# A change to a kernel

A Trainium2 kernel in Tile for eight cores. Each change is traced through the code before it is run; then its result is given, and at the end why.

## The inputs

From the reference program:

~~~python
D_MODEL = 1024
BATCH = 1
SEQ = 1024
DEPTH = 1
ATT_HEADS = 8
ATT_HEAD_DIM = 64
ATT_WIDTH = ATT_HEADS * ATT_HEAD_DIM
Q_BLOCK = 128
FORGET_BIAS_CENTER = 2.0
GM_GROUPS = 4
GM_GROUP_DIM = 128
GM_WIDTH = GM_GROUPS * GM_GROUP_DIM
GM_CHUNK = 128
PEER_HEADS = 8
PEER_KEY_DIM = 256
PEER_HALF = PEER_KEY_DIM // 2
N_KEYS = 128
N_EXPERTS = N_KEYS * N_KEYS
PEER_TOPK = 16
PEER_TOK_BLOCK = 128
IN_COLS = 3 * ATT_WIDTH + ATT_HEADS + 2 * GM_WIDTH + 2 * D_MODEL
SPLIT_POINTS = (ATT_WIDTH, 2 * ATT_WIDTH, 3 * ATT_WIDTH, 3 * ATT_WIDTH + ATT_HEADS,
                3 * ATT_WIDTH + ATT_HEADS + 2 * GM_WIDTH,
                3 * ATT_WIDTH + ATT_HEADS + 2 * GM_WIDTH + D_MODEL)
EPS = 1e-6
kernel_name = "fox_gmlp_peer_adaln_hybrid"
_drawn_inputs = setup_float32
def setup_float32(seed: int = 0) -> dict:
    key = jax.random.key(0)
    ks = jax.random.split(key, 20)
    nrm = jax.random.normal
    L, D = DEPTH, D_MODEL
    return {
        "x": nrm(ks[0], (BATCH, SEQ, D), jnp.float32),
        "c": nrm(ks[1], (BATCH, D), jnp.float32),
        "w_mod": nrm(ks[2], (L, D, 6 * D), jnp.float32) * (0.5 * D ** -0.5),
        "b_mod": nrm(ks[3], (L, 6 * D), jnp.float32) * 0.02,
        "norm1_g": 1.0 + 0.05 * nrm(ks[4], (L, D), jnp.float32),
        "w_in": nrm(ks[5], (L, D, IN_COLS), jnp.float32) * D ** -0.5,
        "b_forget": FORGET_BIAS_CENTER + 0.5 * nrm(ks[6], (L, ATT_HEADS), jnp.float32),
        "ln_v_g": 1.0 + 0.05 * nrm(ks[7], (L, GM_WIDTH), jnp.float32),
        "w_spatial": nrm(ks[8], (L, GM_GROUPS, GM_CHUNK, GM_CHUNK), jnp.float32) * GM_CHUNK ** -0.5,
        "b_spatial": 1.0 + 0.1 * nrm(ks[9], (L, GM_GROUPS, GM_CHUNK), jnp.float32),
        "w_branch_a": nrm(ks[10], (L, ATT_WIDTH, D), jnp.float32) * ATT_WIDTH ** -0.5,
        "w_branch_b": nrm(ks[11], (L, GM_WIDTH, D), jnp.float32) * GM_WIDTH ** -0.5,
        "w_out": nrm(ks[12], (L, D, D), jnp.float32) * D ** -0.5,
        "norm2_g": 1.0 + 0.05 * nrm(ks[13], (L, D), jnp.float32),
        "w_query": nrm(ks[14], (L, D, PEER_HEADS * PEER_KEY_DIM), jnp.float32) * D ** -0.5,
        "sub_keys": nrm(ks[15], (L, PEER_HEADS, 2, N_KEYS, PEER_HALF), jnp.float32) * PEER_HALF ** -0.5,
        "expert_u": nrm(ks[16], (L, N_EXPERTS, D), jnp.float32) * D ** -0.5,
        "expert_v": nrm(ks[17], (L, N_EXPERTS, D), jnp.float32) * PEER_HEADS ** -0.5,
        "final_g": 1.0 + 0.05 * nrm(ks[18], (D,), jnp.float32),
    }
def setup_float32(seed=0):
    import zlib
    import numpy as np
    out = dict(_drawn_inputs(seed))
    spreads = {}
    factors = {'b_mod': 3.358,
     'norm1_g': 4.522,
     'b_forget': 2.716,
     'ln_v_g': 8.0,
     'b_spatial': 4.318,
     'norm2_g': 14.066}
    for name, (base, spread) in spreads.items():
        noise = np.random.default_rng([zlib.crc32(name.encode()), seed]).standard_normal(out[name].shape)
        drawn = base * np.exp(spread * noise) if base else spread * noise
        out[name] = __import__('jax').numpy.asarray(drawn.astype(out[name].dtype))
    for name, factor in factors.items():
        out[name] = (out[name] * factor).astype(out[name].dtype)
    return out
def setup_inputs():
    return {k: jnp.asarray(v).astype(jnp.bfloat16) for k, v in setup_float32(0).items()}
~~~

## The kernel

This version passes the check below. Parts that the changes do not touch are left out, as marked.

~~~python
import numpy as np
import ml_dtypes
import concourse.bass as bass
from concourse import mybir
AF = mybir.ActivationFunctionType
OP = mybir.AluOpType
AX = mybir.AxisListType
F32 = mybir.dt.float32
BF16 = mybir.dt.bfloat16
I32 = mybir.dt.int32
U16 = mybir.dt.uint16
PS = bass.MemoryType.PSUM
GROUPS = [list(range(8))]
EPS = 1e-6
CORES = ("core_a", "core_b", "hbm")
TC = 16
def input_shard_spec():
    return {
        "w_mod": (None, None, CORES),
        "b_mod": (None, CORES),
        "b_forget": (None, CORES),
        "expert_u": (None, CORES, None),
        "expert_v": (None, CORES, None),
    }
def _consts():
    bf = ml_dtypes.bfloat16
    ident = np.eye(128, dtype=np.float32)
    tri = np.triu(np.ones((128, 128), np.float32))
    neg = np.where(np.arange(128)[None, :] > np.arange(128)[:, None], -1e30, 0.0).astype(np.float32)
    mask = np.zeros((112, 8), np.float32)
    for r in range(24):
# ... lines 32 to 34 left out
    iota = np.tile(np.arange(128, dtype=np.int32), (128, 1))
    iob = np.repeat(np.arange(128, dtype=np.float32), TC)[None, :]
    return dict(
        identb=ident.astype(bf), identf=ident, tri=tri, neg=neg.astype(bf), negt=neg.T.astype(bf),
        mask=mask, iota=iota, iob=iob.astype(bf),
    )
def kernel(tc, ins, outs):
    nc = tc.nc
    out = outs[0]
    V, A, T, G, S = nc.vector, nc.scalar, nc.tensor, nc.gpsimd, nc.sync
    KB = 1024
    pid = nc.sync.partition_id()
    cd = {k: nc.inline_tensor(np.ascontiguousarray(v), name="k_" + k) for k, v in _consts().items()}
    with (
        tc.tile_pool(name="m", bufs=1) as m,
        tc.tile_pool(name="sm", bufs=1) as sm,
        tc.tile_pool(name="psum", bufs=1, space=PS) as psum,
    ):
        def at(kb, shape, dt, name, bufs=1):
            return m.tile(shape, dt, name=name, tag=name, offset=int(kb * KB), bufs=bufs)
        def ps1(shape, dt=F32, name="ps1"):
            return psum.tile(shape, dt, name=name, tag="b1", bufs=4)
        def ps2(shape, dt=F32, name="ps2"):
            return psum.tile(shape, dt, name=name, tag="b2", bufs=2)
        identb = sm.tile([128, 128], BF16, name="identb")
        identf = sm.tile([128, 128], F32, name="identf")
        iota = sm.tile([128, 128], I32, name="iota")
        mod_cols = sm.tile([128, 48], F32, name="mod_cols")
        ng = sm.tile([128, 2, 8], BF16, name="ng")
        mhalf = sm.tile([128, 1], F32, name="mhalf")
        epst = sm.tile([128, 1], F32, name="epst")
        c_sb = sm.tile([128, 8], BF16, name="c_sb")
        bfor = sm.tile([128, 1], BF16, name="bfor")
        mask8 = sm.tile([112, 8], F32, name="mask8")
        tiles = (tc, ins, out, nc, pid, cd, at, ps1, ps2, m, sm)
        with tc.manual_schedule():
            _body(*tiles, identb, identf, iota, mod_cols, ng, mhalf, epst, c_sb, bfor, mask8)
def _body(tc, ins, out, nc, pid, cd, at, ps1, ps2, m, sm, identb, identf, iota, mod_cols, ng, mhalf, epst, c_sb, bfor,
          mask8):
    V, A, T, G, S = nc.vector, nc.scalar, nc.tensor, nc.gpsimd, nc.sync
    KB = 1024
    A.preload_act_table_set("natural_log_exp_and_others")
    S.dma_start(out=c_sb[:], in_=ins["c"][0, :].rearrange("(p k) -> p k", p=128))
    w_mod = at(90, [128, 8, 768], BF16, "w_mod")
    wmd = ins["w_mod"][0].rearrange("(p k) m -> p k m", p=128)
    S.dma_start(out=w_mod[:, 0:4], in_=wmd[:, 0:4])
    S.dma_start(out=w_mod[:, 4:8], in_=wmd[:, 4:8])
    b_mod = at(50, [1, 768], BF16, "b_mod")
    S.dma_start(out=b_mod[:], in_=ins["b_mod"][:, :])
    S.dma_start(out=identb[:], in_=cd["identb"][:, :])
    def ring(name):
        return m.tile([128, 1024], BF16, name=name, tag="ring", offset=122 * KB, bufs=8)
    xs = []
    wall = at(146, [128, 8, 577], BF16, "wall")
    w_in = ins["w_in"][0].rearrange("(k p) c -> p k c", p=128)
    def xload(b):
        xt = ring("xt")
        S.dma_start(out=xt[:], in_=ins["x"][0, b * 128:(b + 1) * 128, :])
        xs.append(xt)
    def wload(c0, c1, src):
        S.dma_start(out=wall[:, :, c0:c1], in_=w_in[:, :, bass.ds(src, c1 - c0)])
    for b in range(4):
        xload(b)
    wload(128, 192, pid * 64 + 1024)
    wload(192, 193, pid + 1536)
    wload(0, 64, pid * 64)
    wload(64, 128, pid * 64 + 512)
    for b in range(4, 8):
        xload(b)
    wload(193, 321, pid * 128 + 1544)
    for w, nm in enumerate(("norm1_g", "norm2_g")):
        A.dma_start(out=ng[:, w, :], in_=ins[nm][0, :].rearrange("(k p) -> p k", p=128))
    A.dma_start(out=bfor[:], in_=ins["b_forget"][0:1, 0:1].broadcast_to([128, 1]))
    A.dma_start(out=identf[:], in_=cd["identf"][:, :])
    tri = at(6, [128, 128], F32, "tri")
    neg = at(4, [128, 128], BF16, "neg")
    negt = at(4.25, [128, 128], BF16, "negt")
    lng = at(6.5, [128, 512], BF16, "lng")
    wsp = at(7.5, [128, 4, 128], BF16, "wsp")
    bsp = at(8.5, [128, 4, 128], BF16, "bsp")
    S.dma_start(out=mask8[:], in_=cd["mask"][:, :])
    S.dma_start(out=tri[:], in_=cd["tri"][:, :])
    S.dma_start(out=neg[:], in_=cd["neg"][:, :])
    S.dma_start(out=negt[:], in_=cd["negt"][:, :])
    wload(321, 449, pid * 128 + 2568)
    wload(449, 577, pid * 128 + 3592)
    S.dma_start(out=wsp[:], in_=ins["w_spatial"][0].rearrange("g t s -> t g s"))
    S.dma_start(out=lng[:], in_=ins["ln_v_g"][0:1, :].broadcast_to([128, 512]))
    S.dma_start(out=bsp[:], in_=ins["b_spatial"][0:1].broadcast_to([128, 4, 128]))
    V.memset(mhalf[:], -0.5)
    V.memset(epst[:], EPS)
    qT = at(186.5, [112, 1024], BF16, "qT")
    kT = at(188.5, [112, 1024], BF16, "kT")
    vb = at(199.75, [128, 8, 65], BF16, "vb")
    one = sm.tile([128, 128], F32, name="one")
    lf = sm.tile([128, 9], F32, name="lf")
    cp = sm.tile([128, 88], BF16, name="cp")
    mp = sm.tile([128, 112], BF16, name="mp")
# ... lines 133 to 140 left out
    sc = sm.tile([128, 8], F32, name="sc")
    sil = sm.tile([128, 8], BF16, name="sil")
    A.activation(sc[:], c_sb[:], AF.Exp, scale=-1.0)
    V.tensor_scalar(sc[:], sc[:], 1.0, None, OP.add)
    V.reciprocal(sc[:], sc[:])
    V.tensor_tensor(sil[:], sc[:], c_sb[:], OP.mult)
    mrow = at(52, [1, 768], F32, "mrow")
    pms = [ps1([1, 384], name="pm") for _ in range(2)]
    for k in range(8):
        for j in range(2):
            T.matmul(pms[j][:], sil[:, k:k + 1], w_mod[:, k, j * 384:(j + 1) * 384], start=k == 0, stop=k == 7)
    for j in range(2):
        V.tensor_tensor(mrow[:, j * 384:(j + 1) * 384], pms[j][:], b_mod[:, j * 384:(j + 1) * 384], OP.add)
    mod8 = at(56, [8, 768], F32, "mod8")
    with tc.collective(replica_groups=GROUPS, shared_outs=[mod8[:]], sems=1) as cc:
        inc = cc.remote_dma_broadcast_einops(
            mod8[:], mrow[:], remote_sem=cc.sems[0], repeat="R p f -> S (R p) f")
        cc.wait_inc(cc.sems[0], inc, acquire=[mod8[:]])
    xT = at(74, [128, 8, 1024], BF16, "xT")
    ssq = sm.tile([128, 8], F32, name="ssq")
    rst = sm.tile([128, 8], F32, name="rst")
    a1 = sm.tile([128, 8], F32, name="a1")
    a2 = sm.tile([128, 8], F32, name="a2")
    shb = sm.tile([128, 8, 2], BF16, name="shb")
    wm = at(155.25, [128, 8, 577], BF16, "wm")
    for b in range(8):
        junk = at(190.5, [128, 1024], BF16, "junk")
        A.activation(junk[:], xs[b][:], AF.Square, accum_out=ssq[:, b:b + 1])
        pt = ps1([128, 8, 128], BF16, name="pt")
        for k in range(8):
            T.transpose(pt[:, k, :], xs[b][:, k * 128:(k + 1) * 128], identb[:])
        V.tensor_copy(xT[:, :, b * 128:(b + 1) * 128], pt[:])
    A.activation(rst[:], ssq[:], AF.Ln, scale=1.0 / 1024, bias=epst[:])
    A.activation(rst[:], rst[:], AF.Exp, scale=-0.5)
    pmc = ps1([128, 6, 8], name="pmc")
    for j in range(6):
        T.transpose(pmc[:, j, :], mod8[:, j * 128:(j + 1) * 128], identf[0:8, 0:8])
    V.tensor_copy(mod_cols[:].rearrange("p (r j) -> p j r", j=6), pmc[:])
    V.scalar_tensor_tensor(a1[:], mod_cols[:, 8:16], 1.0, ng[:, 0, :], OP.add, OP.mult)
    V.tensor_copy(shb[:, :, 0], mod_cols[:, 0:8])
    V.tensor_tensor(shb[:, :, 1], mod_cols[:, 0:8], shb[:, :, 0], OP.subtract)
    for k in range(8):
        V.tensor_scalar(wm[:, k, 0:193], wall[:, k, 0:193], a1[:, k:k + 1], None, OP.mult)
    rhl = sm.tile([128, 8, 2], BF16, name="rhl")
    V.tensor_copy(rhl[:, :, 0], rst[:])
    V.tensor_tensor(rhl[:, :, 1], rst[:], rhl[:, :, 0], OP.subtract)
    V.scalar_tensor_tensor(a2[:], mod_cols[:, 32:40], 1.0, ng[:, 1, :], OP.add, OP.mult)
    for k in range(8):
        A.activation(wm[:, k, 193:321], wall[:, k, 193:321], AF.Copy, scale=a1[:, k:k + 1])
    for k in range(8):
        G.tensor_scalar(wm[:, k, 321:577], wall[:, k, 321:577], a1[:, k:k + 1], None, OP.mult)
    keysT = at(0, [128, 16, 128], BF16, "keysT")
    def keys_tr(l8):
        pk = ps1([128, 8, 128], BF16, name="pk")
        for n in range(8):
            T.transpose(pk[:, n, :], kn[:, l8 * 8 + n, :], identb[:])
        A.copy(keysT[:].rearrange("d l (a j) -> d j l a", j=16)[:, l8 * 8:l8 * 8 + 8],
               pk[:].rearrange("d j (l a) -> d j l a", a=8))
    uT = at(10, [128, 8, 2048], BF16, "uT")
    uns = {}
    def uload(e):
        uns[e] = ring("un")
        return S.dma_start(out=uns[e][:], in_=ins["expert_u"][0, e * 128:(e + 1) * 128, :])
    def after(late, early):
        tc.add_manual_dep(late.ins, early.ins.name, mybir.DependencyInfo(
            mybir.DependencyClass.Sync, mybir.DependencyReason.DATA), reason="issue order of loads and exchanges")
    def utr(e, eng, big=False):
        pu = (ps2 if big else ps1)([128, 8, 128], BF16, name="pu")
        for k in range(8):
            T.transpose(pu[:, k, :], uns[e][:, k * 128:(k + 1) * 128], identb[:])
        if eng is A:
            A.copy(uT[:, :, e * 128:(e + 1) * 128], pu[:])
        elif eng is V:
            V.tensor_copy(uT[:, :, e * 128:(e + 1) * 128], pu[:])
        else:
            return pu
    kn = at(98, [128, 16, 128], BF16, "kn")
    S.dma_start(out=kn[:], in_=ins["sub_keys"][0].rearrange("h p (a j) d -> (h p a) j d", j=16))
    for e in range(8):
        uload(e)
    wb = at(138, [128, 4, 1024], BF16, "wb")
    S.dma_start(out=wb[:], in_=ins["w_branch_b"][0].rearrange("(k p) m -> p k m", p=128))
    wa = at(90, [128, 4, 1024], BF16, "wa")
    S.dma_start(out=wa[:], in_=ins["w_branch_a"][0].rearrange("(k p) m -> p k m", p=128))
    x_own = at(180.5, [128, 1024], BF16, "x_own")
    S.dma_start(out=x_own[:], in_=ins["x"][0, bass.ds(pid * 128, 128), :])
    wo = at(106, [128, 8, 1024], BF16, "wo")
    S.dma_start(out=wo[:], in_=ins["w_out"][0].rearrange("(k p) m -> p k m", p=128))
    mdram = nc.dram_tensor("mod_scratch", [8, 768], F32)
    mflat = mdram[:, :].rearrange("r f -> (r f)")
    S.dma_start(out=mdram[:, :], in_=mod8[:])
    g1row = at(176.5, [128, 1024], F32, "g1row")
    S.dma_start(out=g1row[:], in_=mflat[2048:3072].unsqueeze(0).broadcast_to([128, 1024]))
    pbv = ps1([128, 65], name="pbv")
    for k in range(8):
        for w in range(2):
            T.matmul(pbv[:], shb[:, k, w:w + 1].broadcast_to([128, 128]), wall[:, k, 128:193],
                     start=k + w == 0, stop=k + w == 8)
    pbq = ps1([128, 2], name="pbq")
    for k in range(8):
        T.matmul(pbq[:], wall[:, k, 0:128], shb[:, k, :], start=k == 0, stop=k == 7)
    vbias = sm.tile([128, 65], F32, name="vbias")
    biasq = sm.tile([128, 1], F32, name="biasq")
    bias3 = sm.tile([128, 3], F32, name="bias3")
    bq8 = sm.tile([128, 1], F32, name="bq8")
    fbias = sm.tile([128, 1], F32, name="fbias")
    V.tensor_copy(vbias[:], pbv[:])
    V.tensor_tensor(fbias[:], vbias[:, 64:65], bfor[:], OP.add)
    V.tensor_reduce(biasq[:], pbq[:], AX.X, OP.add)
    V.tensor_scalar(bq8[:], biasq[:], 0.125, None, OP.mult)
    pv = ps2([128, 8, 128], name="pv")
    for b in range(8):
        for k in range(8):
            T.matmul(pv[:, b, 0:65], xT[:, k, b * 128:(b + 1) * 128], wm[:, k, 128:193], start=k == 0, stop=k == 7)
    prb = ps2([128, 8, 128], name="prb")
    for b in range(8):
        for w in range(2):
            T.matmul(prb[:, b, :], rhl[:, b, w:w + 1].broadcast_to([128, 128]), identb[:], start=w == 0, stop=w == 1)
    rb = at(182.5, [128, 1024], F32, "rb")
    pqs = []
    def qkmm(h):
        pq = ps1([128, 512], name="pq")
        for k in range(8):
            T.matmul(pq[:], wm[:, k, 0:128], xT[:, k, h * 512:(h + 1) * 512], start=k == 0, stop=k == 7)
        pqs.append(pq)
    qkmm(0)
    vt = at(195, [128, 8, 65], F32, "vt")
    fl = sm.tile([128, 8], F32, name="fl")
    nab = sm.tile([128, 8], F32, name="nab")
    lex = sm.tile([128, 8], F32, name="lex")
# ... lines 271 to 284 left out
    def qk_evac(h):
        hs = slice(h * 512, (h + 1) * 512)
        qk = at(170.5, [128, 512], F32, "qk", bufs=2)
        V.tensor_tensor(qk[:], pqs[h][:], rb[:, hs], OP.mult)
        A.activation(qT[0:64, hs], qk[0:64, :], AF.Identity, scale=0.125, bias=bq8[0:64, :])
        A.activation(kT[0:64, hs], qk[64:128, :], AF.Identity, bias=biasq[64:128, :])
    zs = at(164.5, [128, 8, 128], BF16, "zs")
    zgs = [at(166.5 + 2 * n, [128, 8, 128], BF16, "zg%d" % n) for n in range(2)]
    def zmm(n, h):
        pz = ps1([128, 512], name="pz")
        for k in range(8):
            T.matmul(pz[:], wm[:, k, 193 + n * 128:321 + n * 128], xT[:, k, h * 512:(h + 1) * 512],
                     start=k == 0, stop=k == 7)
        return pz
    zts = {}
    def zcopy(h, pz):
        zts[h] = at(66 + 2 * h, [128, 512], F32, "zt0%d" % h)
        A.copy(zts[h][:], pz[:])
    def zevac(n, h, pz):
        zt = at(70, [128, 512], F32, "zt", bufs=2)
        V.tensor_tensor(zt[:], pz[:], rb[:, h * 512:(h + 1) * 512], OP.mult)
        return A.activation(zgs[n - 1][:, h * 4:(h + 1) * 4, :], zt[:].rearrange("p (b t) -> p b t", b=4), AF.Identity,
                     bias=bias3[:, n:n + 1])
    r1 = sm.tile([128, 8], F32, name="r1")
    r2 = sm.tile([128, 8], F32, name="r2")
# ... lines 310 to 317 left out
    def cumrows(hf):
        ms = slice(4 * hf, 4 * hf + 4)
        V.tensor_tensor(kT[64:88, hf * 512:(hf + 1) * 512].rearrange("p (b k) -> p b k", b=4),
                        pct[64:88, :].unsqueeze(1).broadcast_to([24, 4, 128]),
                        mask8[64:88, ms].unsqueeze(2).broadcast_to([24, 4, 128]), OP.mult)
# ... lines 323 to 331 left out
    mxs = sm.tile([128, 8], F32, name="mxs")
    mres = sm.tile([128, 8], F32, name="mres")
# ... lines 334 to 340 left out
    def smm(i):
        n = (i + 1) * 128
        sp = ps2([128, 1024], name="sp")
        for c0 in range(0, n, 512):
            c1 = min(n, c0 + 512)
            last = c1 == n
            T.matmul(sp[:, c0:c1], qT[0:88, i * 128:n], kT[0:88, c0:c1], start=True, stop=not last)
            if last:
                T.matmul(sp[:, i * 128:n], identb[:], neg[:], start=False, stop=True)
        return sp
    def smx(i, sp):
        V.tensor_reduce(mxs[:, i:i + 1], sp[:, 0:(i + 1) * 128], AX.X, OP.max, negate=True)
    def mparts(hf):
        ms = slice(4 * hf, 4 * hf + 4)
        V.tensor_copy(mp[:, 96 + 4 * hf:100 + 4 * hf], mxs[:, ms])
        V.tensor_tensor(mres[:, ms], mxs[:, ms], mp[:, 96 + 4 * hf:100 + 4 * hf], OP.subtract)
        V.tensor_copy(mp[:, 104 + 4 * hf:108 + 4 * hf], mres[:, ms])
        pmt = ps1([112, 128], BF16, name="pmt")
        T.transpose(pmt[:], mp[:], identb[:])
        return pmt
    def mrows(hf, pmt):
        V.tensor_tensor(qT[96:112, hf * 512:hf * 512 + 512].rearrange("p (b k) -> p b k", b=4),
                        pmt[96:112, :].unsqueeze(1).broadcast_to([16, 4, 128]),
                        mask8[96:112, 4 * hf:4 * hf + 4].unsqueeze(2).broadcast_to([16, 4, 128]), OP.mult)
    def pexp(hf, j):
        q0 = max(j * 128, hf * 512)
        n = hf * 512 + 512 - q0
        st_ = ps1([128, 512], name="st_")
        diag = j >= 4 * hf
        T.matmul(st_[:, 0:n], kT[:, j * 128:(j + 1) * 128], qT[:, q0:q0 + n], start=True, stop=not diag)
        if diag:
            T.matmul(st_[:, 0:128], identb[:], negt[:], start=False, stop=True)
        o = off[hf, j]
        A.activation(pT[:, o:o + n // 128, :], st_[:, 0:n].rearrange("p (b q) -> p b q", q=128), AF.Exp)
    yT = at(151, [128, 1024], BF16, "yT")
    def pvy(hf):
        py = ps1([128, 4, 128], name="py")
        for i in range(4 * hf, 4 * hf + 4):
            for j in range(i + 1):
                T.matmul(py[:, i % 4, 0:65], pT[:, off[hf, j] + i - max(j, 4 * hf), :], vb[:, j, :],
                         start=j == 0, stop=j == i)
        return py
    def yout(hf, py):
        rs = sm.tile([128, 4], F32, name="rs", tag="rs", bufs=2)
        ysc = at(153, [128, 4, 2, 64], BF16, "ysc", bufs=2)
        V.reciprocal(rs[:], py[:, :, 64])
        V.tensor_tensor(ysc[:], py[:, :, 0:64].unsqueeze(2).broadcast_to([128, 4, 2, 64]),
                        rs[:].unsqueeze(2).unsqueeze(3).broadcast_to([128, 4, 2, 64]), OP.mult)
        pyt = ps1([128, 4, 128], BF16, name="pyt")
        for i in range(4):
            T.transpose(pyt[:, i, :], ysc[:, i].rearrange("t w d -> t (w d)"), identb[:])
        return V.tensor_copy(yT[:, hf * 512:(hf + 1) * 512].rearrange("p (b q) -> p b q", b=4), pyt[:])
# ... lines 393 to 438 left out
    def wqload(n):
        w = at(42 + 8 * n, [128, 2, 2048], BF16, "wq%d" % n)
        wqs.append(w)
        return S.dma_start(out=w[:], in_=wqd[:, 2 * n:2 * n + 2])
    wqload(0)
    rv = sm.tile([128, 1], F32, name="rv")
    st = sm.tile([128, 6], F32, name="st")
    mv = sm.tile([128, 2], F32, name="mv")
# ... lines 447 to 450 left out
    with tc.collective(replica_groups=GROUPS, shared_outs=[zr[:], ya[:], zgr[0][:], zgr[1][:]], sems=4) as cc:
        inc1 = cc.remote_dma_broadcast_einops(ya[:], yT[:], remote_sem=cc.sems[1], rearrange=a2a)
        inc0 = cc.remote_dma_broadcast_einops(
            zr[:], zs[:].rearrange("p r t -> p (r t)"), remote_sem=cc.sems[0], rearrange=a2a)
        cc.wait_inc(cc.sems[0], inc0, acquire=[zr[:]])
        zevac(1, 0, zmm(1, 0))
        pw = ps1([128, 4, 128], BF16, name="pw")
# ... lines 458 to 464 left out
        for g in range(4):
            T.transpose(pvv[:, g, :], zr[:, 4 + g, :], identb[:])
        V.bn_stats(st[:], pvv[:].rearrange("p g t -> p (g t)"))
        V.bn_aggr(mv[:], st[:])
        V.tensor_scalar(rv[:], mv[:, 1:2], EPS, None, OP.add)
        G.tensor_tensor(rv[:], rv[:], mhalf[:], OP.pow)
        zevac(2, 0, zmm(2, 0))
        V.tensor_scalar(vl[:], pvv[:].rearrange("p g t -> p (g t)"), mv[:, 0:1], rv[:], OP.subtract, OP.mult)
        V.tensor_tensor(vl2[:], vl[:], lng[:], OP.mult)
        g_done = zevac(2, 1, zmm(2, 1))
        cc.wait_inc(cc.sems[1], inc1, acquire=[ya[:]])
        inc3 = cc.remote_dma_broadcast_einops(
            zgr[1][:], zgs[1][:].rearrange("p r t -> p (r t)"), remote_sem=cc.sems[3], rearrange=a2a)
        cc.wait_inc(cc.sems[2], inc2, acquire=[zgr[0][:]])
        cc.wait_inc(cc.sems[3], inc3, acquire=[zgr[1][:]])
    after(wqload(1), g_done)
    wqload(2)
# ... lines 482 to 485 left out
    for n in range(2):
        A.activation(gts[n][:], zgr[n][:], AF.Tanh, scale=0.5)
    pmx = ps1([128, 4, 128], name="pmx")
    for g in range(4):
        T.matmul(pmx[:, g, :], vl2[:, g * 128:(g + 1) * 128], wsT[:, g, :], start=True, stop=True)
    ybf = at(158.5, [128, 4, 128], F32, "ybf")
    ybT = at(149, [128, 4, 128], BF16, "ybT")
    V.tensor_tensor(ybf[:], pmx[:], bsp[:], OP.add)
    V.tensor_tensor(ybT[:], ybf[:], zr[:, 0:4, :], OP.mult)
    ma = at(186.5, [128, 8, 128], F32, "ma")
    mb = at(182.5, [128, 8, 128], F32, "mb")
    mgT = at(190.5, [128, 8, 128], BF16, "mgT")
    pa = ps2([128, 8, 128], name="pa")
    for n in range(8):
        for k in range(4):
            T.matmul(pa[:, n, :], wa[:, k, n * 128:(n + 1) * 128], yp[:, k, :], start=k == 0, stop=k == 3)
    pb = ps2([128, 8, 128], name="pb")
    for n in range(8):
        for k in range(4):
            T.matmul(pb[:, n, :], wb[:, k, n * 128:(n + 1) * 128], ybT[:, k, :], start=k == 0, stop=k == 3)
    V.scalar_tensor_tensor(ma[:], gts[0][:], 1.0, pa[:], OP.add, OP.mult)
    for n in range(0, 8, 4):
        V.scalar_tensor_tensor(mb[:, n:n + 4], gts[1][:, n:n + 4, :], 1.0, pb[:, n:n + 4], OP.add, OP.mult)
        V.tensor_tensor(mgT[:, n:n + 4], ma[:, n:n + 4], mb[:, n:n + 4], OP.add)
    utr(4, A)
    h2T = at(4, [128, 8, 128], BF16, "h2T")
    x1 = at(6, [128, 1024], F32, "x1")
    ss2 = sm.tile([128, 2], F32, name="ss2")
    rs2 = sm.tile([128, 1], F32, name="rs2")
    t1 = at(192.5, [128, 1024], F32, "t1")
    for h in range(2):
        hs = slice(h * 512, (h + 1) * 512)
        po = ps1([128, 512], name="po")
        for k in range(8):
            T.matmul(po[:], mgT[:, k, :], wo[:, k, hs], start=k == 0, stop=k == 7)
        V.tensor_tensor(t1[:, hs], po[:], g1row[:, hs], OP.mult)
        V.tensor_tensor(x1[:, hs], t1[:, hs], x_own[:, hs], OP.add)
        jk = at(164.5, [128, 512], BF16, "jk")
        A.activation(jk[:], x1[:, hs], AF.Square, accum_out=ss2[:, h:h + 1])
    keys_tr(0)
    keys_tr(1)
    utr(5, A)
    utr(6, A, True)
    for e in range(12, 15):
        uload(e)
    S.dma_start(out=iota[:], in_=cd["iota"][:, :])
    iob = at(186.5, [128, 128, TC], BF16, "iob")
    S.dma_start(out=iob[:].rearrange("p i t -> p (i t)"), in_=cd["iob"][0:1, :].broadcast_to([128, 128 * TC]))
    V.tensor_tensor(rs2[:], ss2[:, 0:1], ss2[:, 1:2], OP.add)
    V.tensor_scalar(rs2[:], rs2[:], 1.0 / 1024, EPS, OP.mult, OP.add)
    G.tensor_tensor(rs2[:], rs2[:], mhalf[:], OP.pow)
    xn2 = at(197, [128, 1024], BF16, "xn2")
    V.tensor_scalar(xn2[:], x1[:], rs2[:], None, OP.mult)
    phs = [ps1([128, 4, 128], BF16, name="ph") for _ in range(2)]
    for k in range(8):
        T.transpose(phs[k // 4][:, k % 4, :], xn2[:, k * 128:(k + 1) * 128], identb[:])
    for k in range(4):
        V.tensor_scalar(h2T[:, k, :], phs[0][:, k, :], a2[:, k:k + 1], mod_cols[:, 24 + k:25 + k], OP.mult, OP.add)
    for k in range(4, 8):
        h2_done = A.activation(h2T[:, k, :], phs[1][:, k - 4, :], AF.Identity, scale=a2[:, k:k + 1],
                               bias=mod_cols[:, 24 + k:25 + k])
    h2all = at(74, [128, 8, 8, 128], BF16, "h2all")
    with tc.collective(replica_groups=GROUPS, shared_outs=[h2all[:]], sems=1) as cc:
        inc = cc.remote_dma_broadcast_einops(
            h2all[:].rearrange("p r k t -> p r (k t)"), h2T[:].rearrange("p k t -> p (k t)"),
            remote_sem=cc.sems[0], repeat="R p f -> S p R f")
        cc.wait_inc(cc.sems[0], inc, acquire=[h2all[:]])
    act = at(90, [128, 16, 8, 128], BF16, "act")
    units = [(e, th) for th in range(2) for e in range(16)]
    def unit(n):
        for e, th in units[:n]:
            pe = ps1([128, 4, 128], name="pe")
            for k in range(8):
                T.matmul(pe[:], uT[:, k, e * 128:(e + 1) * 128], h2all[:, th * 4:(th + 1) * 4, k, :],
                         start=k == 0, stop=k == 7)
            A.activation(act[:, e, th * 4:(th + 1) * 4, :], pe[:], AF.Gelu_apprx_tanh)
        del units[:n]
    top = at(190.5, [128, 16, 16], F32, "top")
    qhl = {}
    def query(l4):
        pq2 = ps1([128, 4, 128], name="pq2")
        for n in range(4):
            l = l4 * 4 + n
            for k in range(8):
                T.matmul(pq2[:, n, :], wqs[k // 2][:, k % 2, l * 128:(l + 1) * 128], h2T[:, k, :], start=k == 0, stop=k == 7)
        qh = at(162.5, [128, 4, 128], BF16, "qh", bufs=4)
        ql = at(166.5, [128, 4, 128], BF16, "ql", bufs=4)
        A.copy(qh[:], pq2[:])
        V.tensor_tensor(ql[:], pq2[:], qh[:], OP.subtract)
        qhl[l4] = qh, ql
    def score(l8):
        sk = at(170.5, [128, 8, 128], F32, "sk", bufs=2)
        psc = ps2([128, 8, 128], name="psc")
        for n in range(8):
            qh, ql = qhl[(l8 * 8 + n) // 4]
            T.matmul(psc[:, n, :], qh[:, n % 4, :], keysT[:, l8 * 8 + n, :], start=True, stop=False)
            T.matmul(psc[:, n, :], ql[:, n % 4, :], keysT[:, l8 * 8 + n, :], start=False, stop=True)
        V.scalar_tensor_tensor(sk[:].bitcast(I32), psc[:].bitcast(I32), -128,
                               iota[:].unsqueeze(1).broadcast_to([128, 8, 128]), OP.bitwise_and, OP.bitwise_or)
        return sk
    def topk(l8, sk):
        ls = range(8)
        for n in ls:
            V.max(top[:, l8 * 8 + n, 0:8], sk[:, n, :])
        for n in ls:
            V.match_replace(sk[:, n, :], top[:, l8 * 8 + n, 0:8], sk[:, n, :], -3e38)
        for n in ls:
            V.max(top[:, l8 * 8 + n, 8:16], sk[:, n, :])
# ... lines 594 to 601 left out
    for n in range(8):
        utr(8 + n, A)
        unit(1)
    top4 = top[:].rearrange("t (h p) a -> t h p a", p=2)
    it = at(191.5, [128, 16, 16], I32, "it")
    it4 = it[:].rearrange("t (h p) a -> t h p a", p=2)
    topi = top[:].bitcast(I32).rearrange("t (h p) a -> t h p a", p=2)
    V.tensor_scalar(it4[:, :, 0, :], topi[:, :, 0, :], 127, 7, OP.bitwise_and, OP.logical_shift_left)
    V.tensor_scalar(it4[:, :, 1, :], topi[:, :, 1, :], 127, None, OP.bitwise_and)
    cand = at(192.5, [128, 8, 50], F32, "cand")
    cidx = at(194.25, [128, 8, 50], I32, "cidx")
    off_ = 0
    for a0, nb in ((0, 16), (1, 8), (2, 5), (3, 4), (4, 3), (5, 2), (6, 2), (7, 2)):
        o = slice(off_, off_ + nb)
        V.tensor_tensor(cand[:, :, o], top4[:, :, 1, 0:nb],
                        top4[:, :, 0, a0:a0 + 1].broadcast_to([128, 8, nb]), OP.add)
        V.tensor_tensor(cidx[:, :, o], it4[:, :, 1, 0:nb],
                        it4[:, :, 0, a0:a0 + 1].broadcast_to([128, 8, nb]), OP.bitwise_or)
        off_ += nb
    o = slice(off_, off_ + 8)
    V.tensor_tensor(cand[:, :, o], top4[:, :, 0, 8:16], top4[:, :, 1, 0:1].broadcast_to([128, 8, 8]), OP.add)
    V.tensor_tensor(cidx[:, :, o], it4[:, :, 0, 8:16], it4[:, :, 1, 0:1].broadcast_to([128, 8, 8]), OP.bitwise_or)
    assert off_ + 8 == 50
    m1 = sm.tile([128, 8, 8], F32, name="m1")
    m2 = sm.tile([128, 8, 8], F32, name="m2")
    tmp = at(196, [128, 8, 50], F32, "tmp")
    ex = at(197.75, [128, 8, 50], F32, "ex")
    for h in range(8):
        V.max(m1[:, h, :], cand[:, h, :])
    V.tensor_tensor(ex[:], cand[:], m1[:, :, 0:1].broadcast_to([128, 8, 50]), OP.subtract)
    A.activation(ex[:], ex[:], AF.Exp)
    for h in range(8):
        V.match_replace(tmp[:, h, :], m1[:, h, :], cand[:, h, :], -3e38)
    for h in range(8):
        V.max(m2[:, h, :], tmp[:, h, :])
    unit(4)
    V.tensor_tensor(tmp[:], cand[:], m2[:, :, 7:8].broadcast_to([128, 8, 50]), OP.is_ge)
    V.tensor_tensor(ex[:], ex[:], tmp[:], OP.mult)
    zz = sm.tile([128, 8], F32, name="zz")
    V.tensor_reduce(zz[:], ex[:], AX.X, OP.add)
    V.reciprocal(zz[:], zz[:])
    key = at(192.5, [128, 8, 50], F32, "key")
    keyh = key[:].bitcast(BF16).rearrange("t h (c two) -> t h c two", two=2)
    keyu = key[:].bitcast(U16).rearrange("t h (c two) -> t h c two", two=2)
    V.tensor_tensor(keyh[:, :, :, 1], ex[:], zz[:].unsqueeze(2).broadcast_to([128, 8, 50]), OP.mult)
    V.tensor_copy(keyu[:, :, :, 0], cidx[:])
    ww = at(190.5, [128, 8, 16], F32, "ww")
# ... lines 649 to 657 left out
    V.tensor_scalar(ij[:, 0, :], wi, 7, 127, OP.logical_shift_right, OP.bitwise_and)
    V.tensor_scalar(ij[:, 1, :], wi, 127, None, OP.bitwise_and)
    V.tensor_copy(sl[:, 0:2, :], ij[:])
    V.tensor_copy(sl[:, 2, :], ww[:].rearrange("t h a -> t (h a)").bitcast(BF16).rearrange(
        "t (s two) -> t s two", two=2)[:, :, 1])
    psl = ps1([128, 3, 128], BF16, name="psl")
    for n in range(3):
        T.transpose(psl[:, n, :], sl[:, n, :], identb[:])
    slT = at(197.75, [128, 3, 128], BF16, "slT")
    V.tensor_copy(slT[:], psl[:])
    unit(1)
    vv0 = at(154, [128, 16, 512], BF16, "vv0")
    vsrc = ins["expert_v"][0].rearrange("(e p) d -> p e d", p=128)
    grecv = at(122, [128, 2, 8, 16, 64], BF16, "grecv")
    gsend = at(42, [128, 2, 128, 64], BF16, "gsend")
    for n in range(4):
        d = S.dma_start(out=vv0[:, n * 4:n * 4 + 4], in_=vsrc[:, n * 4:n * 4 + 4, 0:512])
        if n == 0:
            after(d, h2_done)
    for ch in range(2):
        for t0 in range(0, 64, TC):
            ts = slice(ch * 64 + t0, ch * 64 + t0 + TC)
            ohi = at(170.5, [128, 128, TC], BF16, "ohi", bufs=2)
            ohj = at(178.5, [128, 128, TC], BF16, "ohj", bufs=2)
            V.tensor_tensor(ohj[:], slT[:, 1, ts].unsqueeze(1).broadcast_to([128, 128, TC]), iob[:], OP.is_equal)
            V.tensor_tensor(ohi[:], slT[:, 0, ts].unsqueeze(1).broadcast_to([128, 128, TC]), iob[:], OP.is_equal)
            V.tensor_tensor(ohi[:], ohi[:], slT[:, 2, ts].unsqueeze(1).broadcast_to([128, 128, TC]), OP.mult)
            for t1_ in range(0, TC, 8):
                pgm = ps2([128, 8, 128], name="pgm")
                for t in range(8):
                    T.matmul(pgm[:, t, :], ohj[:, :, t1_ + t], ohi[:, :, t1_ + t], start=True, stop=True)
                A.copy(gsend[:, ch, :, t0 + t1_:t0 + t1_ + 8].rearrange("p i t -> p t i"), pgm[:])
            unit(1 + (t0 // TC) % 2)
        with tc.collective(replica_groups=GROUPS, shared_outs=[grecv[:, ch]], sems=1) as cc:
            inc = cc.remote_dma_broadcast_einops(
                grecv[:, ch].rearrange("p r i t -> p r (i t)"),
                gsend[:, ch].rearrange("p i t -> p (i t)"),
                remote_sem=cc.sems[0], rearrange="R p (S f) -> S p R f")
            cc.wait_inc(cc.sems[0], inc, acquire=[grecv[:, ch]])
    for r in range(8):
        if r == 4:
            unit(99)
        for ch in range(2):
            V.tensor_tensor(act[:, :, r, ch * 64:(ch + 1) * 64], act[:, :, r, ch * 64:(ch + 1) * 64],
                            grecv[:, ch, r], OP.mult)
    vv1 = at(10, [128, 16, 512], BF16, "vv1")
    for n in range(4):
        S.dma_start(out=vv1[:, n * 4:n * 4 + 4], in_=vsrc[:, n * 4:n * 4 + 4, 512:1024])
    g2row = at(170.5, [128, 1024], F32, "g2row")
    fgrow = at(174.5, [128, 1024], BF16, "fgrow")
    t2s = at(178.5, [128, 1024], F32, "t2s")
    yo = at(182.5, [128, 1024], BF16, "yo")
    sqj = at(184.5, [128, 512], BF16, "sqj")
    S.dma_start(out=g2row[:], in_=mflat[5120:6144].unsqueeze(0).broadcast_to([128, 1024]))
    S.dma_start(out=fgrow[:], in_=ins["final_g"][:].unsqueeze(0).broadcast_to([128, 1024]))
    ss3 = sm.tile([128, 3], F32, name="ss3")
    rs3 = sm.tile([128, 1], F32, name="rs3")
    chunks = ((0, 512, 26, 186.5), (512, 384, 34, 194.5), (896, 128, 40, 42))
    recvs = [at(kb, [128, 8, dn], BF16, "recv%d" % c) for c, (d0, dn, _, kb) in enumerate(chunks)]
    reds = [at(kb, [128, dn], F32, "red%d" % c) for c, (dn, kb) in enumerate(((512, 176.5), (384, 44), (128, 46)))]
    def resid(c):
        d0, dn = chunks[c][:2]
        cs = slice(d0, d0 + dn)
        V.tensor_reduce(reds[c][:], recvs[c][:].rearrange("p r d -> p d r"), AX.X, OP.add)
        V.tensor_tensor(t2s[:, cs], reds[c][:], g2row[:, cs], OP.mult)
        V.tensor_tensor(x1[:, cs], x1[:, cs], t2s[:, cs], OP.add)
        A.activation(sqj[:, 0:dn], x1[:, cs], AF.Square, accum_out=ss3[:, c:c + 1])
        V.tensor_tensor(t2s[:, cs], x1[:, cs], fgrow[:, cs], OP.mult)
    with tc.collective(replica_groups=GROUPS, shared_outs=[q[:] for q in recvs], sems=3) as cc:
        for c, (d0, dn, pkb, _) in enumerate(chunks):
            vvd, v0 = (vv0, d0) if d0 < 512 else (vv1, d0 - 512)
            part = at(pkb, [128, 8, dn], BF16, "part%d" % c)
            for r in range(8):
                po2 = ps1([128, dn], name="po2")
                for e in range(16):
                    T.matmul(po2[:], act[:, e, r, :], vvd[:, e, v0:v0 + dn], start=e == 0, stop=e == 15)
                A.copy(part[:, r, :], po2[:])
            inc = cc.remote_dma_broadcast_einops(
                recvs[c][:], part[:].rearrange("p s d -> p (s d)"), remote_sem=cc.sems[c],
                rearrange="R p (S d) -> S p R d")
            cc.wait_inc(cc.sems[c], inc, acquire=[recvs[c][:]])
            if c:
                resid(c - 1)
        resid(2)
    V.tensor_reduce(rs3[:], ss3[:], AX.X, OP.add)
    V.tensor_scalar(rs3[:], rs3[:], 1.0 / 1024, EPS, OP.mult, OP.add)
    G.tensor_tensor(rs3[:], rs3[:], mhalf[:], OP.pow)
    yas = [at(74 + 4 * n, [128, 8, 256], BF16, "yall%d" % n) for n in range(4)]
    V.tensor_scalar(yo[:, 0:256], t2s[:, 0:256], rs3[:], None, OP.mult)
    A.activation(yo[:, 256:512], t2s[:, 256:512], AF.Copy, scale=rs3[:])
    V.tensor_scalar(yo[:, 512:1024], t2s[:, 512:1024], rs3[:], None, OP.mult)
    with tc.collective(replica_groups=GROUPS, shared_outs=[y[:] for y in yas], sems=4) as cc:
        incs = [cc.remote_dma_broadcast_einops(
            yas[n][:], yo[:, n * 256:(n + 1) * 256], remote_sem=cc.sems[n], repeat="R p f -> S p R f")
            for n in range(4)]
        for n in range(4):
            cc.wait_inc(cc.sems[n], incs[n], acquire=[yas[n][:]])
    for n in range(4):
        S.dma_start(out=out[0].rearrange("(r p) d -> p r d", p=128)[:, :, n * 256:(n + 1) * 256], in_=yas[n][:])
~~~

## The check

Each version is built for the chip and then run in the instruction-level simulator with its race detector on. The run must end, and the outputs must be finite and agree with the reference within bounds. A version can fail by a data race, a semaphore race, a deadlock, NaN or inf, wrong values, a read of memory that it has not written, or a refusal by the build. The simulator fills memory that was never written with NaN and refuses most reads of bytes that still belong to an earlier tile. Tile gives a tile its slot at its first write; tiles of one tag take their slots in the order in which the code first writes them, while other ready work may be reordered; a deadlock over slots is found when the kernel is built.

## Change 1, to the kernel above

~~~diff
--- before.py
+++ after.py
@@ -60,7 +60,7 @@
         identf = sm.tile([128, 128], F32, name="identf")
         iota = sm.tile([128, 128], I32, name="iota")
         mod_cols = sm.tile([128, 48], F32, name="mod_cols")
-        ng = sm.tile([128, 2, 8], BF16, name="ng")
+        ng = sm.tile([128, 3, 8], BF16, name="ng")
         mhalf = sm.tile([128, 1], F32, name="mhalf")
         epst = sm.tile([128, 1], F32, name="epst")
         c_sb = sm.tile([128, 8], BF16, name="c_sb")
@@ -82,6 +82,9 @@
     b_mod = at(50, [1, 768], BF16, "b_mod")
     S.dma_start(out=b_mod[:], in_=ins["b_mod"][:, :])
     S.dma_start(out=identb[:], in_=cd["identb"][:, :])
+    ngr = at(59.5, [24, 128], BF16, "ngr")
+    for w, g in enumerate((ins["norm1_g"][0, :], ins["norm2_g"][0, :], ins["final_g"][:])):
+        S.dma_start(out=ngr[w * 8:w * 8 + 8, :], in_=g.rearrange("(k p) -> k p", p=128))
     def ring(name):
         return m.tile([128, 1024], BF16, name=name, tag="ring", offset=122 * KB, bufs=8)
     xs = []
@@ -102,8 +105,6 @@
     for b in range(4, 8):
         xload(b)
     wload(193, 321, pid * 128 + 1544)
-    for w, nm in enumerate(("norm1_g", "norm2_g")):
-        A.dma_start(out=ng[:, w, :], in_=ins[nm][0, :].rearrange("(k p) -> p k", p=128))
     A.dma_start(out=bfor[:], in_=ins["b_forget"][0:1, 0:1].broadcast_to([128, 1]))
     A.dma_start(out=identf[:], in_=cd["identf"][:, :])
     tri = at(6, [128, 128], F32, "tri")
@@ -172,6 +173,9 @@
         V.tensor_copy(xT[:, :, b * 128:(b + 1) * 128], pt[:])
     A.activation(rst[:], ssq[:], AF.Ln, scale=1.0 / 1024, bias=epst[:])
     A.activation(rst[:], rst[:], AF.Exp, scale=-0.5)
+    png = ps1([128, 24], BF16, name="png")
+    T.transpose(png[:], ngr[:], identb[0:24, 0:24])
+    V.tensor_copy(ng[:].rearrange("p w k -> p (w k)"), png[:])
     pmc = ps1([128, 6, 8], name="pmc")
     for j in range(6):
         T.transpose(pmc[:, j, :], mod8[:, j * 128:(j + 1) * 128], identf[0:8, 0:8])
@@ -551,14 +555,14 @@
             remote_sem=cc.sems[0], repeat="R p f -> S p R f")
         cc.wait_inc(cc.sems[0], inc, acquire=[h2all[:]])
     act = at(90, [128, 16, 8, 128], BF16, "act")
-    units = [(e, th) for th in range(2) for e in range(16)]
+    units = [(e, ch) for ch in range(2) for e in range(16)]
     def unit(n):
-        for e, th in units[:n]:
-            pe = ps1([128, 4, 128], name="pe")
+        for e, ch in units[:n]:
+            cs = slice(ch * 64, ch * 64 + 64)
+            pe = ps1([128, 8, 64], name="pe")
             for k in range(8):
-                T.matmul(pe[:], uT[:, k, e * 128:(e + 1) * 128], h2all[:, th * 4:(th + 1) * 4, k, :],
-                         start=k == 0, stop=k == 7)
-            A.activation(act[:, e, th * 4:(th + 1) * 4, :], pe[:], AF.Gelu_apprx_tanh)
+                T.matmul(pe[:], uT[:, k, e * 128:(e + 1) * 128], h2all[:, :, k, cs], start=k == 0, stop=k == 7)
+            A.activation(act[:, e, :, cs], pe[:], AF.Gelu_apprx_tanh)
         del units[:n]
     top = at(190.5, [128, 16, 16], F32, "top")
     qhl = {}
@@ -694,63 +698,103 @@
                 gsend[:, ch].rearrange("p i t -> p (i t)"),
                 remote_sem=cc.sems[0], rearrange="R p (S f) -> S p R f")
             cc.wait_inc(cc.sems[0], inc, acquire=[grecv[:, ch]])
-    for r in range(8):
-        if r == 4:
-            unit(99)
-        for ch in range(2):
-            V.tensor_tensor(act[:, :, r, ch * 64:(ch + 1) * 64], act[:, :, r, ch * 64:(ch + 1) * 64],
-                            grecv[:, ch, r], OP.mult)
+    def gmul(ch):
+        cs = slice(ch * 64, ch * 64 + 64)
+        for e in range(16):
+            V.tensor_tensor(act[:, e, :, cs], act[:, e, :, cs], grecv[:, ch, :, e, :], OP.mult)
+    gmul(0)
+    unit(99)
+    x1h = at(178.5, [128, 1024], BF16, "x1h")
+    x1l = at(180.5, [128, 1024], BF16, "x1l")
+    x1T = at(186.5, [128, 8, 128], F32, "x1T")
+    dfg = at(198.5, [128, 8, 128], BF16, "dfg")
+    A.copy(x1h[:], x1[:])
+    V.tensor_tensor(x1l[:], x1[:], x1h[:], OP.subtract)
+    px = ps2([128, 8, 128], name="px")
+    for k in range(8):
+        T.matmul(px[:, k, :], x1h[:, k * 128:(k + 1) * 128], identb[:], start=True, stop=False)
+        T.matmul(px[:, k, :], x1l[:, k * 128:(k + 1) * 128], identb[:], start=False, stop=True)
+    A.copy(x1T[:], px[:])
+    V.tensor_tensor(dfg[:], identb[:].unsqueeze(1).broadcast_to([128, 8, 128]),
+                    ng[:, 2, :].unsqueeze(2).broadcast_to([128, 8, 128]), OP.mult)
+    gmul(1)
     vv1 = at(10, [128, 16, 512], BF16, "vv1")
     for n in range(4):
         S.dma_start(out=vv1[:, n * 4:n * 4 + 4], in_=vsrc[:, n * 4:n * 4 + 4, 512:1024])
-    g2row = at(170.5, [128, 1024], F32, "g2row")
-    fgrow = at(174.5, [128, 1024], BF16, "fgrow")
-    t2s = at(178.5, [128, 1024], F32, "t2s")
-    yo = at(182.5, [128, 1024], BF16, "yo")
-    sqj = at(184.5, [128, 512], BF16, "sqj")
-    S.dma_start(out=g2row[:], in_=mflat[5120:6144].unsqueeze(0).broadcast_to([128, 1024]))
-    S.dma_start(out=fgrow[:], in_=ins["final_g"][:].unsqueeze(0).broadcast_to([128, 1024]))
-    ss3 = sm.tile([128, 3], F32, name="ss3")
-    rs3 = sm.tile([128, 1], F32, name="rs3")
-    chunks = ((0, 512, 26, 186.5), (512, 384, 34, 194.5), (896, 128, 40, 42))
-    recvs = [at(kb, [128, 8, dn], BF16, "recv%d" % c) for c, (d0, dn, _, kb) in enumerate(chunks)]
-    reds = [at(kb, [128, dn], F32, "red%d" % c) for c, (dn, kb) in enumerate(((512, 176.5), (384, 44), (128, 46)))]
+    chunks = ((0, 64, 170.5, 42, 190.5), (64, 40, 182.5, 50, 192.5), (104, 24, 178.5, 55, 194))
+    outv = out[0].rearrange("(r p) d -> p r d", p=128)
+    x2s, recvs = {}, {}
+    def vmm(c, ks):
+        t0, tn, pkb = chunks[c][:3]
+        if 0 in ks:
+            parts[c] = at(pkb, [128, 8, 8, tn], BF16, "part%d" % c)
+        for k in ks:
+            vvd, k0 = (vv0, k * 128) if k < 4 else (vv1, k * 128 - 512)
+            po2 = ps1([128, 8, tn], name="po2")
+            for e in range(16):
+                T.matmul(po2[:], vvd[:, e, k0:k0 + 128], act[:, e, :, t0:t0 + tn], start=e == 0, stop=e == 15)
+            A.activation(parts[c][:, :, k, :], po2[:], AF.Copy, scale=mod_cols[:, 40 + k:41 + k])
+    def vsend(c):
+        t0, tn, _, rkb, _ = chunks[c]
+        recvs[c] = at(rkb, [128, 8, 8, tn], BF16, "recv%d" % c)
+        with tc.collective(replica_groups=GROUPS, shared_outs=[recvs[c][:]], sems=1) as cc:
+            inc = cc.remote_dma_broadcast_einops(
+                recvs[c][:].rearrange("p r k t -> p r (k t)"), parts[c][:].rearrange("p s k t -> p (s k t)"),
+                remote_sem=cc.sems[0], rearrange="R p (S f) -> S p R f")
+            cc.wait_inc(cc.sems[0], inc, acquire=[recvs[c][:]])
     def resid(c):
-        d0, dn = chunks[c][:2]
-        cs = slice(d0, d0 + dn)
-        V.tensor_reduce(reds[c][:], recvs[c][:].rearrange("p r d -> p d r"), AX.X, OP.add)
-        V.tensor_tensor(t2s[:, cs], reds[c][:], g2row[:, cs], OP.mult)
-        V.tensor_tensor(x1[:, cs], x1[:, cs], t2s[:, cs], OP.add)
-        A.activation(sqj[:, 0:dn], x1[:, cs], AF.Square, accum_out=ss3[:, c:c + 1])
-        V.tensor_tensor(t2s[:, cs], x1[:, cs], fgrow[:, cs], OP.mult)
-    with tc.collective(replica_groups=GROUPS, shared_outs=[q[:] for q in recvs], sems=3) as cc:
-        for c, (d0, dn, pkb, _) in enumerate(chunks):
-            vvd, v0 = (vv0, d0) if d0 < 512 else (vv1, d0 - 512)
-            part = at(pkb, [128, 8, dn], BF16, "part%d" % c)
+        t0, tn, _, _, kb = chunks[c]
+        ts = slice(t0, t0 + tn)
+        x2 = at(kb, [128, 8, tn], F32, "x2_%d" % c)
+        x2b = at(kb + 6, [128, 8, tn], BF16, "x2b%d" % c)
+        sq = at(kb + 4, [128, 8, tn], BF16, "sq%d" % c)
+        if c < 2:
+            V.tensor_reduce(x2[:], recvs[c][:].rearrange("p r k t -> p k t r"), AX.X, OP.add)
+            V.tensor_tensor(x2[:], x2[:], x1T[:, :, ts], OP.add)
+        else:
+            pr = ps1([128, 8, tn], name="pr")
             for r in range(8):
-                po2 = ps1([128, dn], name="po2")
-                for e in range(16):
-                    T.matmul(po2[:], act[:, e, r, :], vvd[:, e, v0:v0 + dn], start=e == 0, stop=e == 15)
-                A.copy(part[:, r, :], po2[:])
+                T.matmul(pr[:], identb[:], recvs[c][:, r], start=r == 0, stop=r == 7)
+            V.tensor_tensor(x2[:], pr[:], x1T[:, :, ts], OP.add)
+        A.copy(x2b[:], x2[:])
+        V.tensor_tensor(sq[:], x2[:], x2[:], OP.mult)
+        x2s[c] = x2b, sq
+    def final(c):
+        t0, tn = chunks[c][:2]
+        x2b, sq = x2s[c]
+        yo = at(2 * c, [128, 1024], BF16, "yo%d" % c)
+        yall = at((74, 58, 26)[c], [128, 8, 1024], BF16, "yall%d" % c)
+        rs3 = sm.tile([128, 1], F32, name="rs3", tag="rs3", bufs=2)
+        pss = ps1([128, 1], name="pss")
+        for k in range(8):
+            T.matmul(pss[0:tn], sq[:, k, :], oneb[:], start=k == 0, stop=k == 7)
+        pyo = ps2([128, 8, 128], name="pyo")
+        for k in range(8):
+            T.matmul(pyo[0:tn, k, :], x2b[:, k, :], dfg[:, k, :], start=True, stop=True)
+        V.tensor_scalar(rs3[0:tn], pss[0:tn], 1.0 / 1024, EPS, OP.mult, OP.add)
+        G.tensor_tensor(rs3[0:tn], rs3[0:tn], mhalf[0:tn], OP.pow)
+        pyf = pyo[:].rearrange("p k d -> p (k d)")
+        V.tensor_scalar(yo[0:tn, 0:512], pyf[0:tn, 0:512], rs3[0:tn], None, OP.mult)
+        A.activation(yo[0:tn, 512:1024], pyf[0:tn, 512:1024], AF.Copy, scale=rs3[0:tn])
+        with tc.collective(replica_groups=GROUPS, shared_outs=[yall[0:tn]], sems=1) as cc:
             inc = cc.remote_dma_broadcast_einops(
-                recvs[c][:], part[:].rearrange("p s d -> p (s d)"), remote_sem=cc.sems[c],
-                rearrange="R p (S d) -> S p R d")
-            cc.wait_inc(cc.sems[c], inc, acquire=[recvs[c][:]])
-            if c:
-                resid(c - 1)
-        resid(2)
-    V.tensor_reduce(rs3[:], ss3[:], AX.X, OP.add)
-    V.tensor_scalar(rs3[:], rs3[:], 1.0 / 1024, EPS, OP.mult, OP.add)
-    G.tensor_tensor(rs3[:], rs3[:], mhalf[:], OP.pow)
-    yas = [at(74 + 4 * n, [128, 8, 256], BF16, "yall%d" % n) for n in range(4)]
-    V.tensor_scalar(yo[:, 0:256], t2s[:, 0:256], rs3[:], None, OP.mult)
-    A.activation(yo[:, 256:512], t2s[:, 256:512], AF.Copy, scale=rs3[:])
-    V.tensor_scalar(yo[:, 512:1024], t2s[:, 512:1024], rs3[:], None, OP.mult)
-    with tc.collective(replica_groups=GROUPS, shared_outs=[y[:] for y in yas], sems=4) as cc:
-        incs = [cc.remote_dma_broadcast_einops(
-            yas[n][:], yo[:, n * 256:(n + 1) * 256], remote_sem=cc.sems[n], repeat="R p f -> S p R f")
-            for n in range(4)]
-        for n in range(4):
-            cc.wait_inc(cc.sems[n], incs[n], acquire=[yas[n][:]])
-    for n in range(4):
-        S.dma_start(out=out[0].rearrange("(r p) d -> p r d", p=128)[:, :, n * 256:(n + 1) * 256], in_=yas[n][:])
+                yall[0:tn], yo[0:tn], remote_sem=cc.sems[0], repeat="R p f -> S p R f")
+            cc.wait_inc(cc.sems[0], inc, acquire=[yall[0:tn]])
+        S.dma_start(out=outv[t0:t0 + tn], in_=yall[0:tn])
+    parts = {}
+    oneb = sm.tile([128, 1], BF16, name="oneb")
+    V.memset(oneb[:], 1.0)
+    vmm(0, range(8))
+    vsend(0)
+    vmm(1, range(4))
+    resid(0)
+    final(0)
+    vmm(1, range(4, 8))
+    vsend(1)
+    vmm(2, range(7))
+    resid(1)
+    final(1)
+    vmm(2, (7,))
+    vsend(2)
+    resid(2)
+    final(2)
~~~

### Trace

1. The diff, hunk by hunk.
   - `ng` grows to `[128, 3, 8]`.
   - `ngr` (24 x 128 BF16 at 59.5 KB) takes three loads, and the two strided `ng` loads go.
   - A PE transpose through `png` (tag b1) fills `ng`.
   - `unit` tiles by token half `ch`, with `pe` as `[128, 8, 64]`.
   - `gmul(ch)` replaces the loop over r. New tiles: `x1h` 178.5, `x1l` 180.5, `x1T` 186.5, `dfg` 198.5.
   - `chunks` splits tokens 64/40/24. `vmm`, `vsend`, `resid` and `final` replace the tail, with one collective of one semaphore per exchange.

2. `ngr`. 24 rows of 256 bytes occupy 59.5 to 59.75 KB. `mod8` is 56 to 59 KB, `mrow` 52 to 55, so nothing early overlaps. The rows are w*8+k, columns p. `T.transpose(png[:], ngr[:], identb[0:24, 0:24])` gives `[p, w*8+k]`, which matches `ng` read as `p (w k)`. The readers `a1`, `a2` and `dfg` come after this copy. `png` is BF16, the input dtype, as the Trainium skill's PSUM page says of transposes on trn2. This hunk closes.

3. `unit`. `pe` is 8*64 = 512 fp32, 2 KiB, one bank. The moving operand `h2all[:, :, k, cs]` is 128 x (8, 64), in the same order as `act[:, e, :, cs]`. Units are consumed as 8 in the loop, 4, 1, then 1+2+1+2 in exchange 0: 19, so all sixteen ch = 0 units precede `gmul(0)`. Exchange 1 brings it to 25, and `unit(99)` takes the last 7, before `gmul(1)`. `gmul(0)` multiplies only columns 0 to 63, while `unit(99)` writes 64 to 127. Closed.

4. `gmul`. `grecv[:, ch, :, e, :]` is (r, t), 8 x 64, matching `act[:, e, :, cs]`. First trip e = 0, last e = 15; every expert block is covered once per half.

5. The x1 transposition. `x1h` 178.5 to 180.5 and `x1l` 180.5 to 182.5 lie over the old `ohj` slots (178.5 to 186.5), whose last reads are the `pgm` matmuls, earlier. `x1T` is 8*128*4 = 4096 bytes, 186.5 to 190.5, exactly over `iob`, dead after the last one-hots. `px` is two banks; in each 128-column block start=True is followed at once by its accumulating partner, so a later clear of bits harms no open group. `dfg` is 8*128*2 = 2048 bytes, 198.5 to 200.5; `slT` ends at 197.75 + 0.75 = 198.5. These writes close.

6. Numbers of `vmm`. Chunk 0: `po2` 8*64 fp32 is one bank; `part0` 8*8*64*2 = 8192 bytes, 170.5 to 178.5. Scale `mod_cols[:, 40 + k]` is row 5120/128 = 40, the g2 block, per output feature, and d is now on partitions. Right values. Chunk 2: `part2` 8*8*24*2 = 3072 bytes, 178.5 to 181.5, over `x1h` and `x1l`, which die at `px`. Chunk 1: `part1` 8*8*40*2 = 5120 bytes, 182.5 to 187.5.

7. Is `x1T` still live when `part1` is written? `x1T` starts at 186.5, so `part1` shares 186.5 to 187.5 with it. The call order is `vmm(0)`, `vsend(0)`, `vmm(1, range(4))`, `resid(0)`. The first `A.activation(parts[1][:, :, 0, :], ...)` is in `vmm(1, range(4))`. `resid` reads `x1T[:, :, ts]` for c = 0, 1 and 2, all written later in the code. So `x1T` has three remaining readers when `part1` must take its place.

8. What does that wait mean? A tile's release depends on all its accessors, and a tile takes its slot at its first write. The write of `part1` therefore waits on the release of `x1T`, which needs the add in `resid(1)`. That add needs `recvs[1]`, filled by `vsend(1)` from `parts[1]`. So `part1` waits on a reader that itself needs `part1`. This is a cycle in data, which no reordering of engines can break.

9. Could the overlap instead be allowed, giving overwritten bytes? With `x1T` claimed earlier and still holding readers, `part1` cannot get its bytes first; the wait comes before any such read. The result is a stuck slot, visible while building.

10. Remaining tiles of `resid`. c = 0: `x2` 190.5 to 192.5, `sq` 194.5 to 195.5, `x2b` 196.5 to 197.5; no live tile there. c = 1: `kb + 6` = 198.5, `x2b1` 8*40*2 = 640 bytes, 198.5 to 199.125. `dfg` is 198.5 to 200.5 and is read in `final(1)` by `T.matmul(pyo[0:tn, k, :], x2b[:, k, :], dfg[:, k, :], ...)`. The same matmul reads both tiles, so `x2b1` waits for the release of `dfg`, which waits for a matmul that needs `x2b1`. A second cycle. c = 2: `x2b2` 200 to 200.375 also falls inside `dfg`, read in `final(2)`: a third.

11. Exchange buffers. `recv0` 42 to 50, `recv1` 50 to 55, `recv2` 55 to 58 and `yall1` 58 to 74 lie over `gsend` (42 to 74), finished by then. `yall0` 74 to 90 lies over `h2all`, last read in `unit(99)`. `yall2` 26 to 42 lies over the upper part of `uT`, also dead; `vv1` stops at 26. Each exchange has its own collective, one semaphore and one `wait_inc`, so no two increments share a wait. The `oneb` memset precedes its first matmul.

12. `final`. `pyo` is two banks with closed single-matmul groups; `pss[0:tn]` sums the squares over k and partitions, 1024 features. GpSimd touches only `rs3` and `mhalf`, both SBUF. Output rows `outv[t0:t0 + tn]` are 0-63, 64-103, 104-127, covering 128.

13. Weighing. Arithmetic, PSUM and exchanges hold. The fault met first is `part1` at 182.5 running 1 KB into `x1T`, whose later reads depend on `part1`; the `x2b` tiles over `dfg` repeat the pattern. Both are fixed by addresses, on every schedule. The forecast is a deadlock over slots, found at build; a read of another tile's bytes is the less likely form.

Verdict before the run: it deadlocks (chance of passing: 4 in 100).

### Result

The version deadlocked.

~~~text
concourse.bass_interp.DeadlockException: Deadlock detected!
Tile part1_2303 (needed by I-2321, InstActivation from kernel.py::736) is waiting for a slot of tag 'part1' (without tag= or offset=, a tile's tag is its name) of pool 'm' (bufs=1); live tiles on the bytes of that tag's free slots: x1T_2107.
Tile pss_2386 (needed by I-2387, InstMatmult from kernel.py::770) is waiting for a slot of tag 'b1' of pool 'psum' (bufs=4); all of that tag's slots are held by po2_2304, po2_2322, po2_2340, po2_2358.
If the tiles on a line above must be live at the same time, raise bufs= for their tag or give some of them another tag.
If tiles on the same bytes must be live at the same time, give one of them other bytes, for example with offset= or a larger ring window.
Core 0, ins I-2339, InstActivation from kernel.py::736 deadlocked waiting for instruction I-2321, InstActivation from kernel.py::736 to start in instruction I-2339
Core 0, ins I-2357, InstActivation from kernel.py::736 deadlocked waiting for instruction I-2339, InstActivation from kernel.py::736 to start in instruction I-2357
Core 0, ins I-2381, InstTensorCopy from kernel.py::759 deadlocked waiting for instruction I-2375, InstActivation from kernel.py::736 to start in instruction I-2381
Core 0, ins I-2388, InstMatmult from kernel.py::770 deadlocked waiting for instruction I-2387, InstMatmult from kernel.py::770 to start in instruction I-2388
Core 0, ins I-2389, InstMatmult from kernel.py::770 deadlocked waiting for instruction I-2388, InstMatmult from kernel.py::770 to start in instruction I-2389
Core 0, ins I-2393, InstMatmult from kernel.py::770 deadlocked waiting for instruction I-2392, InstMatmu
~~~

## Trying a fix

Steps 7 and 8 found this: part1_2303, awaited by I-2321 at kernel.py line 736, meets live x1T_2107 at 186.5 KB. The pss_2386 line follows, four po2 tiles holding b1. Step 10's x2b1 and x2b2 over dfg need the same cure. The message is cut at its end.

~~~diff
--- before.py
+++ after.py
@@ -722,5 +722,5 @@
     for n in range(4):
         S.dma_start(out=vv1[:, n * 4:n * 4 + 4], in_=vsrc[:, n * 4:n * 4 + 4, 512:1024])
-    chunks = ((0, 64, 170.5, 42, 190.5), (64, 40, 182.5, 50, 192.5), (104, 24, 178.5, 55, 194))
+    chunks = ((0, 64, 170.5, 42, 190.5), (64, 40, 181.5, 50, 192.5), (104, 24, 178.5, 55, 194))
     outv = out[0].rearrange("(r p) d -> p r d", p=128)
     x2s, recvs = {}, {}
@@ -747,5 +747,5 @@
         ts = slice(t0, t0 + tn)
         x2 = at(kb, [128, 8, tn], F32, "x2_%d" % c)
-        x2b = at(kb + 6, [128, 8, tn], BF16, "x2b%d" % c)
+        x2b = at(122 + 2 * c, [128, 8, tn], BF16, "x2b%d" % c)
         sq = at(kb + 4, [128, 8, tn], BF16, "sq%d" % c)
         if c < 2:
~~~

The 5 KB of part1 now fill 181.5 to 186.5, between the end of part2 and the start of x1T. The x2b tiles occupy 122 to 123, 124 to 124.625 and 126 to 126.375, inside grecv, whose last reads are in gmul(1) before any vmm. dfg stays alone at 198.5 to 200.5. No space total grows. The remaining risk is a race or a wrong value in the new tail that the deadlock hid. Chance of passing: 84 in 100.

The patched version passed the check.

The run confirms that the two hunks together clear the reported deadlock and that nothing later fails the check; the patched version was not run on a chip. For the check the patch cures the fault. It gives up neither an overlap nor a part of the change: each `x2b` follows the `gmul(1)` reads of `grecv` anyway. No run tested the `x2b` hunk alone, so its need rests on the addresses.

## Why change 1 failed

The rule, from the message, is that a tile gets its slot only when no live tile is on its bytes. It becomes a deadlock when a remaining reader of the live tile depends on the waiting tile, as the add in `resid(1)` does.

Before the change the send tiles `part0` to `part2` filled 26 to 42 KB, while the residual's operands `g2row`, `fgrow` and `t2s` lay between 170.5 and 182.5, so no send tile met an operand still to be read.

On a chip. The build stops while the instructions are being ordered, so no program exists and nothing reaches a chip.

The trace in hindsight. The forecast was right. Steps 7 and 8 decided it, and step 10 holds by the addresses; the message did not report its two further cycles, since `part1` stopped the build first. The patched version removes those overlaps too, but no run shows them by themselves. The result settles step 9: the write waits rather than overwrites. The backlog on tag `b1` was not foreseen.

To carry over. When a change places new tiles at hand-written offsets, add each tile's size to its offset and check every tile still to be read there, above all one with a reader that depends on the new tile.
